# A change to a kernel

A Trainium2 kernel in raw Bass. Each change is traced through the code before it is run; then its result is given, and at the end why.

## The inputs

From the reference program:

~~~python
D_MODEL = 2048
BATCH = 1
SEQ = 256
DEPTH = 1
PLE_DIM = 256
A_HEADS = 16
A_KV_GROUPS = 4
A_REP = A_HEADS // A_KV_GROUPS
HEAD_DIM = 64
A_WIDTH = A_HEADS * HEAD_DIM
A_KV_WIDTH = A_KV_GROUPS * HEAD_DIM
CMP_LEN = 32
CMP_STRIDE = 16
CMP_RATIO = CMP_LEN // CMP_STRIDE
SEL_BLOCK = 64
SEL_TOP_N = 16
WINDOW = 512
Q_BLOCK = 128
FORCE_BONUS = 1000.0
B_WIDTH = D_MODEL // 2
B_GROUPS = 8
B_GROUP_DIM = B_WIDTH // B_GROUPS
B_CHUNK = 128
N_BRANCHES = 2
NEG = -1e30
EPS = 1e-6
IN_SPLITS = [A_WIDTH,
             6 * A_KV_WIDTH,
             3 * A_HEADS,
             A_WIDTH,
             2 * B_WIDTH,
             B_WIDTH,
             N_BRANCHES * D_MODEL]
IN_WIDTH = int(sum(IN_SPLITS))
SPLIT_IDX = [int(c) for c in np.cumsum(IN_SPLITS)[:-1]]
DEPTH_2 = 2
N_META = 16
GRID_W = 64
EPS_2 = 1e-5
N_EVEN = (DEPTH_2 + 1) // 2
N_ODD = DEPTH_2 // 2
SSD_HEAD_DIM = 64
SSD_WIDTH = D_MODEL
SSD_HEADS = SSD_WIDTH // SSD_HEAD_DIM
SSD_GROUPS = 8
SSD_STATE = 128
def setup_inputs(seed=0):
    out = dict(first_inputs(seed))
    for name, value in second_inputs(seed + 1).items():
        if name != "x":
            out[name + "_2"] = value
    return out
def setup_inputs(seed=0):
    import zlib
    import numpy as np
    out = dict(_drawn_inputs(seed))
    spreads = {}
    factors = {'cmp_pe_k': 8.0,
     'cmp_w1_k': 3.673,
     'cmp_w2_k': 3.627,
     'cmp_pe_v': 5.703,
     'ln_v_g': 7.526,
     'ln_v_b': 8.0,
     'sgu_b': 4.974,
     'e_norm_g_2': 3.155,
     'e_conv_b_2': 3.18,
     'e_ssd_norm_g_2': 4.87,
     'e_dw_b_2': 7.323,
     'e_ln_g_2': 8.0,
     'e_ln_b_2': 8.0,
     'o_norm_g_2': 8.0,
     'o_rpb_2': 8.0,
     'final_norm_g_2': 22.166,
     'e_D_2': 37.911}
    for name, (base, spread) in spreads.items():
        noise = np.random.default_rng([zlib.crc32(name.encode()), seed]).standard_normal(out[name].shape)
        drawn = base * np.exp(spread * noise) if base else spread * noise
        out[name] = __import__('jax').numpy.asarray(drawn.astype(out[name].dtype))
    for name, factor in factors.items():
        out[name] = (out[name] * factor).astype(out[name].dtype)
    return out
~~~

## The kernel

This version passes the check below. Parts that the changes do not touch are left out, as marked.

~~~python
from contextlib import ExitStack
import concourse.bass as bass
from concourse import mybir
F = mybir.dt.float32
R = mybir.dt.float32r
ALU = mybir.AluOpType
ACT = mybir.ActivationFunctionType
AX = mybir.AxisListType
ds = bass.ds
P = 128
D = 2048
DT = D // P
S1 = 256
# ... lines 14 to 18 left out
HEADS, GROUPS = 16, 4
# ... lines 20 to 97 left out
def build(nc, A, out):
    with ExitStack() as ctx:
# ... lines 100 to 102 left out
        def S(name):
            if name not in sems:
                sems[name] = ctx.enter_context(nc.semaphore(name))
            return sems[name]
        raw = [sb(f"raw{i}", [P, CH]) for i in range(RING)]
        whi = [sb(f"whi{i}", [P, CH], R) for i in range(2)]
        wlo = [sb(f"wlo{i}", [P, CH], R) for i in range(2)]
        MH = sb("op_hi", [P, DT, T2], R)
        ML = sb("op_lo", [P, DT, T2], R)
        RES = sb("residual", [P, DT, T2])
        PC = sb("param_cols", [P, DT, NROW])
        ident = sb("ident", [P, P])
        ones = sb("ones", [P, P])
        triF = sb("tri_f", [P, P])
        triB = sb("tri_b", [P, P])
        rstd = sb("rstd", [P, T2])
        ms = sb("ms", [P, T2])
        slopes = sb("slopes", [P, HEADS])
        nslopes = sb("nslopes", [P, HEADS])
        gates = sb("gates", [P, 2, 3 * HEADS])
        small = sb("small", [P, 64])
        Dcol = sb("d_cols", [P, DT])
        AN = 20352
        arena = sb("arena", [P, AN])
        ps = ctx.enter_context(nc.psum_tensor("ps", [P, 8, 512], F))
        def ar(off, *dims):
            n = 1
            for d in dims:
                n *= d
            assert off + n <= AN, (off, dims)
            v = arena[:, off:off + n]
            if len(dims) == 1:
                return v
            names = "abcd"[:len(dims)]
            kw = {names[i]: dims[i] for i in range(len(dims))}
            return v.rearrange(f"p ({' '.join(names)}) -> p {' '.join(names)}", **kw)
# ... lines 139 to 145 stand in the diff
        KX = ar(6144, 4, S1)
        SOb = ar(9856, 2, 2, S1)
        PTb = ar(2048, 2, 512)
        DM = ar(19860, 384)
        OA = ar(11392, 8, S1)
        W1 = [ar(6144, CMP_LEN, P), ar(10240, CMP_LEN, P)]
        W2 = [ar(5120, P), ar(5248, P)]
        peT = ar(5376, 2, CMP_LEN)
        KB = ar(18900, CMP_LEN, 2, NC)
        hidN = ar(7424, P)
        GT = ar(7168, S1)
        VCB = [ar(12928, 512), ar(9216, 512)]
        Pc = ar(15424, 2, HEADS, NC)
        PcT = ar(10880, 2, 2, P)
        BC = ar(16416, 2, HEADS, NC)
        MC = ar(16896, 2, HEADS, NC)
        KCD = ar(17376, GROUPS, NC)
        VCN = ar(17440, S1)
        hid = ar(17700, 2, NC)
        dcb = ar(18060, 2, NC)
        dc_i = ar(18100, 2 * NC)
        DMi = ar(18140, 384)
        cmx = ar(18540, 32)
        cz = ar(18580, 32)
        cco = ar(18620, 32)
        ZA = ar(13440, 8, S1)
        UV = ar(15488, 16, S1)
        Vv = ar(17536, 8, S1)
        ZB = ar(7168, 8, S1)
        SQv = ar(9216, 8, S1)
        VN = ar(9216, 2, 8, P)
# ... lines 177 to 180 left out
        GA = ar(2048, 16, S1)
# ... lines 182 to 240 left out
        W_in = A["w_in"][0].rearrange("(t p) n -> p t n", p=P)
        W_ein = A["e_w_in_2"][0].rearrange("(t p) n -> p t n", p=P)
        W_eout = A["e_w_out_2"][0].rearrange("(t p) n -> p t n", p=P)
        W_oin = A["o_w_in_2"][0].rearrange("(t p) n -> p t n", p=P)
        W_oout = A["o_w_out_2"][0].rearrange("(t p) n -> p t n", p=P)
        W_up = {k: A[f"w_up_{k}"][0].rearrange("(t p) n -> p t n", p=P) for k in "ab"}
        W_out = A["w_out"][0].rearrange("(t p) n -> p t n", p=P)
        W_pg = A["w_ple_gate"][0].rearrange("(t p) n -> p t n", p=P)
        W_ple = A["w_ple"][0].rearrange("(t p) n -> p t n", p=P)
# ... lines 250 to 264 left out
        src_ready, mh_ready, ml_ready = S("src_ready"), S("mh_ready"), S("ml_ready")
# ... lines 266 to 296 left out
        def split_hi(act, c, n):
            if c >= CHUNKS:
                return
            if n == 0:
                act.wait_ge(landed[c % RING], 16 * (c // RING + 1))
            if c >= 2:
                same = KIND[c] == KIND[c - 2]
                act.wait_ge(half_done, 2 * c + n - 3 if same else 2 * c - 2)
            nc.scalar.activation(half_view(whi[c % 2], c, n), half_view(raw[c % RING], c, n), ACT.Copy).then_inc(hi_ready, 1)
# ... lines 306 to 312 left out
        def halves(eng, kind, c):
            for n in range(2):
                if kind == "act":
                    split_hi(eng, c, n)
                else:
                    split_lo(eng, kind, c, n)
        def pair_wait(eng, s, j):
            eng.wait_ge(half_done, 2 * (s.c0 + (j + 1) * s.chunks // s.pairs))
        def stream_side(eng, kind, name, evac=None, extra=None, pre=None):
            s = ST[name]
            per = s.chunks // s.pairs
            for i in range(s.chunks):
                if pre is not None:
                    pre(i)
                halves(eng, kind, s.c0 + i + 2)
# ... lines 328 to 333 left out
        def multiply(pe, s, i, n, NT, off=0, tile0=0, need=None):
# ... lines 335 to 341 left out
            for k in range(8):
                t = tile0 + 8 * (i % cpp) + k
                if need is not None and n == 0 and j == 0:
                    g0, groups = SPL[need]
                    per = 8 * cpp // groups
                    if (t - tile0) % per == 0:
                        pe.wait_ge(ml_ready, g0 + (t - tile0) // per + 1)
# ... lines 349 to 356 left out
        def stream_pe(pe, name, NT=S1, off=0, tile0=0, need=None, lo=0, hi=None):
            s = ST[name]
            for i in range(lo, s.chunks if hi is None else hi):
                for n in range(2):
                    multiply(pe, s, i, n, NT, off, tile0, need)
        def narrow(pe, name, n, NT):
            s = ST[name]
            c = s.c0
            pe.wait_ge(acc_free, s.p0 - 1)
            for h in range(2):
                lo_wait(pe, c, h)
            wh = whi[c % 2][:, 0:DT * n].rearrange("p (t n) -> p t n", t=DT)
            wl = wlo[c % 2][:, 0:DT * n].rearrange("p (t n) -> p t n", t=DT)
            o = ps[0:n, 2 * (s.p0 % 2), 0:NT]
            for t in range(DT):
                xh, xl = MH[:, t, 0:NT], ML[:, t, 0:NT]
                nc.tensor.matmul(o, wh[:, t, :], xh, start=(t == 0), stop=False)
                nc.tensor.matmul(o, wh[:, t, :], xl, start=False, stop=False)
                mm = nc.tensor.matmul(o, wl[:, t, :], xh, start=False, stop=(t == DT - 1))
            mm.then_inc(half_done, 2)
        def pairof(par):
            return slice(2 * par, 2 * par + 2)
        def split_op_act(act, name, src, hi, per, free_at=0, only=None):
            g0, n = SPL[name]
            if free_at:
                act.wait_ge(half_done, 2 * free_at)
            for g in range(n) if only is None else [only]:
                act.wait_ge(src_ready, g0 + g + 1)
                nc.scalar.activation(hi(g), src(g), ACT.Copy).then_inc(mh_ready, 1)
        def split_op_dve(dve, name, src, hi, lo, g):
            g0, n = SPL[name]
# ... lines 388 to 395 stand in the diff
        norm_half, norm_ms, norm_rt = S("norm_half"), S("norm_ms"), S("norm_rt")
        NORM = {n: i for i, n in enumerate(["cf"])}
        sq_done, sq_used, sq_total = S("sq_done"), S("sq_used"), S("sq_total")
        def hi_scaled(act, name, src, row, g, free_at):
            g0, _ = SPL[name]
            act.wait_ge(half_done, 2 * free_at)
            act.wait_ge(src_ready, g0 + g + 1)
            for t in range(4 * g, 4 * g + 4):
                x = src(t)
                ins = nc.scalar.activation(MH[:, t, 0:x.shape[-1]], x, ACT.Copy, scale=PC[:, t, row:row + 1])
            ins.then_inc(mh_ready, 1)
        def lo_scaled(dve, name, src, row, g):
            g0, _ = SPL[name]
            dve.wait_ge(mh_ready, g0 + g + 1)
            for t in range(4 * g, 4 * g + 4):
                x = src(t)
                NT = x.shape[-1]
                ins = nc.vector.scalar_tensor_tensor(out=ML[:, t, 0:NT], in0=x, scalar=PC[:, t, row:row + 1],
                                                     in1=MH[:, t, 0:NT].bitcast(F), op0=ALU.mult, op1=ALU.subtract)
            ins.then_inc(ml_ready, 1)
        def square_pair(act, e, j, src):
            if j >= 3:
                act.wait_ge(sq_used, 7 * e + j - 2)
            nc.scalar.activation(SQZ[:, 0 if j == 0 else 1 + j % 2, :, 0:src.shape[-1]], src, ACT.Square).then_inc(sq_done, 1)
        def sum_pair(dve, e, j, NT):
            dve.wait_ge(sq_done, 8 * e + j + 1)
            if j >= 2:
                dve.wait_ge(sq_used, 7 * e + j - 1)
            nc.vector.tensor_tensor(SQZ[:, 0, :, 0:NT], SQZ[:, 0, :, 0:NT], SQZ[:, 1 + j % 2, :, 0:NT], ALU.add).then_inc(sq_used, 1)
        def total_pe(pe, e, bank, NT):
            pe.wait_ge(sq_used, 7 * e + 7)
            for k in range(2):
                mm = nc.tensor.matmul(ps[:, bank, 0:NT], ones[:, :], SQZ[:, 0, k, 0:NT], start=(k == 0), stop=(k == 1))
            mm.then_inc(sq_total, 1)
# ... lines 430 to 439 stand in the diff
            load_chunk(sp_eng, s, 0, raw[s.c0 % RING][:, 0:DT * 48].rearrange("p (t n) -> p t n", t=DT),
                       W_in[:, :, C_GATE:C_ZA])
            for n in ("kvw", "zuz", "merge"):
                load_stream(sp_eng, n)
            s = ST["ple"]
            for i in range(2):
                load_chunk(sp_eng, s, i, raw[(s.c0 + i) % RING][:, :].rearrange("p (t n) -> p t n", t=2),
                           W_ple[:, :, 1024 * i:1024 * i + 1024])
            for n in ("upa", "upb", "out1", "pgate", "gv"):
                load_stream(sp_eng, n)
            s = ST["dt"]
            load_chunk(sp_eng, s, 0, raw[s.c0 % RING][:, 0:DT * 64].rearrange("p (t n) -> p t n", t=DT),
                       W_ein[:, :, E_DT:E_ZB])
            for n in ("gg", "xs", "bc"):
                load_stream(sp_eng, n)
            sp_eng.wait_ge(S("cum_rows_ready"), 2)
            for d in range(2):
                nc.sync.dma_start(cum_dram[d * SH:(d + 1) * SH, :], CF[0:SH, d, :]).then_inc(S("cum_stored"), 16)
            sp_eng.wait_ge(S("cum_stored"), 32)
            sp_eng.wait_ge(S("tri_free"), 1)
            def load_rows(G, hp):
                if G > 0:
                    sp_eng.wait_ge(S("seg_exp"), 4 * G - 2 + 2 * hp)
                src = bass.AP(cum_dram.tensor, G * (4 * T2) + hp * 2 * T2,
                              [[0, P], [SH * T2, 2], [T2, 2], [1, T2]])
                nc.sync.dma_start(ROWS[:, hp], src).then_inc(S(f"rows_landed_{hp}"), 16)
            def rows_after(i):
                if i == 0:
                    load_rows(0, 0)
                    load_rows(0, 1)
                elif 5 <= i <= 18:
# ... lines 471 to 475 left out
            def load_bias(H):
                e = H % 6
                sp_eng.wait_ge(S("bias_used"), max(0, 2 * (H // 2) - 4) + SEED)
                for r in range(2):
                    row = KH - 1 - r
                    src = bass.AP(bias_dram.tensor, H * (GRID * 7 * GRID) + row * GRID,
# ... lines 482 to 494 left out
            def gain_row(i):
                if i == 0:
                    sp_eng.wait_ge(S("n_pv"), SH + SEED)
                    nc.sync.dma_start(FNG, bass.AP(A["final_norm_g_2"].tensor, 0, [[0, P], [1, D]])).then_inc(S("final_g_landed"), 16)
            load_stream(sp_eng, "o3", between=gain_row)
            for half in range(2):
                for tt in range(2):
                    cols = slice(1024 * half, 1024 * half + 1024)
                    sp_eng.wait_ge(S(("out_by_act", "out_by_dve")[tt]), half + 1)
                    nc.sync.dma_start(out[0, P * tt:P * tt + P, cols], onat[:, tt, cols]).then_inc(S("out_stored"), 16)
            sp_eng.wait_ge(S("out_stored"), 4 * 16)
        @block.gpsimd
        def _(pool):
# ... lines 508 to 510 left out
            def one(name, chunks=1):
                for i in range(chunks):
                    halves(pool, "pool", ST[name].c0 + i + 2)
            def diag(t, cmp, step):
                nc.gpsimd.affine_select(out=t[:, :], in_=ones[:, :], compare_op=cmp, fill=0.0, base=0,
                                        pattern=[[step, P]], channel_multiplier=-step).then_inc(S("consts_ready"), 1)
            g.do(nc.gpsimd.memset(ones[:, :], 1.0))
# ... lines 518 to 523 left out
            srcs = [(A[n], r, 1) for n, r in rows]
            srcs += [(A["final_g"].rearrange("(a n) -> a n", a=1), R_FINAL, 1),
                     (A["e_dw_w_2"][0], R_DW, K31),
                     (A["e_conv_w_2"][0].rearrange("k (h n) -> (k h) n", h=2), R_CW, 2 * K5),
                     (A["e_conv_b_2"].rearrange("a (h n) -> (a h) n", h=2), R_CB, 2),
                     (A["meta_tokens_2"], R_META, META)]
            for src, r, n in srcs:
                nc.gpsimd.dma_start(PR[r:r + n, :], src).then_inc(S("params_landed"), 16)
            nc.gpsimd.dma_start(PR[R_LNV:R_LNV + 1, 0:BW], A["ln_v_g"]).then_inc(S("params_landed"), 16)
            nc.gpsimd.dma_start(PR[R_LNV:R_LNV + 1, BW:D], A["ln_v_b"]).then_inc(S("params_landed"), 16)
            halves(pool, "pool", 0)
            halves(pool, "pool", 1)
# ... lines 536 to 540 left out
            def load_w1(j):
# ... lines 542 to 545 left out
                for half in range(2):
                    o = slice(HD * half, HD * (half + 1))
                    nc.gpsimd.dma_start(W1[j][o, :, HD * half:HD * (half + 1)],
                                        A[f"cmp_w1_{nm}"][0].rearrange("l d e -> d l e")).then_inc(S(f"w1_landed_{nm}"), 16)
                    nc.gpsimd.dma_start(W2[j][o, HD * half:HD * (half + 1)], A[f"cmp_w2_{nm}"][0]).then_inc(S(f"w1_landed_{nm}"), 16)
                    nc.gpsimd.dma_start(peT[o, j, :], A[f"cmp_pe_{nm}"][0].rearrange("l d -> d l"),
# ... lines 552 to 581 left out
            pool.sem_inc(S("masks_ready"), 1)
# ... lines 583 to 595 left out
            for half in range(2):
                src = bass.AP(A["e_D_2"].tensor, half, [[0, HD], [2, DT]])
# ... lines 598 to 607 left out
            nc.gpsimd.dma_start(TAB[0:SH, :, 48:48 + 31], A["o_rpb_2"][0][:, KH:KH + 7, :]).then_inc(S("tab_landed"), 16)
# ... lines 609 to 612 left out
            for row in range(7):
                nc.gpsimd.dma_start(bias_dram[:, :, row, :], bass.AP(tab_dram.tensor, row * P + GRID - 1,
# ... lines 615 to 618 left out
            pool.wait_ge(ml_ready, sum(SPL["h3"]))
# ... lines 620 to 632 left out
            for H in range(SH):
                e = H % 6
                pool.wait_ge(S(f"bias_landed_{e}"), 32 * (H // 6) + 32)
                for qt in range(2):
                    b = BIAS[:, e, qt, META:T2].rearrange("p (j c) -> p j c", j=KH)
                    ins = nc.gpsimd.tensor_tensor(b, b, MW.unsqueeze(1).to_broadcast([P, KH, GRID]), ALU.add)
                ins.then_inc(S("bias_ready"), 1)
            side("o3")
        @block.scalar
        def _(act):
            a = Steps(act, S("act_step"))
            def side(name, evac=None, **kw):
                stream_side(act, "act", name, evac, **kw)
            def one(name, chunks=1):
                for i in range(chunks):
                    halves(act, "act", ST[name].c0 + i + 2)
            def tiles(dst, j):
                return dst[:, 2 * j:2 * j + 2, :]
            def copy_to(dst, fn, NT, scale=1.0):
                def evac(j, par):
                    nc.scalar.activation(tiles(dst, j), ps[:, pairof(par), 0:NT], fn,
                                         scale=scale).then_inc(acc_free, 1)
                return evac
            def via_tmp(fn, name, NT):
                def evac(j, par):
                    if TMPC[name] + j >= 2:
                        act.wait_ge(S("tmp_used"), TMPC[name] + j - 1)
                    nc.scalar.activation(TMP[:, par, :, 0:NT], ps[:, pairof(par), 0:NT], fn).then_inc(acc_free, 1)
                return evac
            for tt in range(2):
                act.wait_ge(S(f"x_landed_{tt}"), 16)
# ... lines 664 to 670 stand in the diff
            def hidden_copy(j):
                def extra(i):
                    if i == 2:
                        act.wait_ge(S("hid_turned"), j + 1)
                        if j:
                            act.wait_ge(S("kc_psum"), 1)
                        nc.scalar.activation(hid, ps[:, 4, 256:256 + 2 * NC].rearrange("p (a n) -> p a n", a=2),
# ... lines 678 to 687 stand in the diff
            side("qb", copy_to(qkvT[:, 4:8], ACT.Copy, S1, scale=HD ** -0.5), extra=hidden_copy(0))
            silu_hidden(1)
            side("kvs", copy_to(qkvT[:, 12:16], ACT.Copy, S1), extra=hidden_copy(1))
            one("gate")
            act.wait_ge(half_done, 2 * ST["gate"].end)
            g_ = GT[0:3 * HEADS, :]
            nc.scalar.activation(g_, ps[0:3 * HEADS, 2 * (ST["gate"].p0 % 2), 0:S1], ACT.Sigmoid).then_inc(acc_free, 1)
            act.wait_ge(S("cmp_shifted"), 1)
            nc.scalar.activation(Pc, Pc, ACT.Exp).then_inc(S("cmp_exp"), 1)
            def kvw_extra(i):
                if i == 2:
                    act.wait_ge(S("pct_psum"), 1)
                    nc.scalar.activation(PcT[0:120], ps[0:120, 6, :].rearrange("p (a b n) -> p a b n", a=2, b=2),
                                         ACT.Copy).then_inc(S("pct_ready"), 1)
            side("kvw", copy_to(qkvT[:, 16:20], ACT.Copy, S1), extra=kvw_extra)
            zu = ST["zuz"]
            def zuz_to(j):
                t = 2 * j
                dst = ZA[:, t:t + 2] if t < 8 else UV[:, t - 8:t - 6] if t < 24 else ZB[:, t - 24:t - 22]
                pair_wait(act, zu, j)
                nc.scalar.activation(dst, ps[:, pairof((zu.p0 + j) % 2), 0:S1], ACT.Copy).then_inc(acc_free, 1)
            def attn_exp(U):
                b, n = U % 2, P * (U % 4 // 2 + 1)
                act.wait_ge(S("a_negmax"), U + 1)
                for h in range(2):
                    ins = nc.scalar.activation(SOb[:, b, h, 0:n], SOb[:, b, h, 0:n], ACT.Exp, bias=small[:, 2 * b + h:2 * b + h + 1],
                                               accum_out=small[:, 8 + 2 * b + h:9 + 2 * b + h])
                ins.then_inc(S("a_exp"), 1)
            split_hi(act, zu.c0 + 2, 0)
            for U in range(UNITS):
                split_hi(act, zu.c0 + U + 2, 1)
# ... lines 719 to 729 left out
                split_hi(act, zu.c0 + U + 3, 0)
            nc.scalar.dma_start(WS, A["sgu_w"][0].rearrange("g t s -> t g s")).then_inc(S("sgu_landed"), 16)
            nc.scalar.dma_start(SGB, bass.AP(A["sgu_b"].tensor, 0, [[0, P], [1, BG * P]]).rearrange("p (g t) -> p g t", g=BG)) \
# ... lines 733 to 735 left out
            for m in range(mg.chunks):
# ... lines 737 to 740 left out
                if m == 0:
                    split_hi(act, mg.c0 + 2, 1)
                else:
                    halves(act, "act", mg.c0 + m + 2)
# ... lines 745 to 760 left out
                if m == 5:
                    act.wait_ge(S("factor_ms"), 3)
                    nc.scalar.activation(rstd[:, 0:S1], ms[:, 0:S1], ACT.Sqrt).then_inc(S("factor_rt"), 1)
                if m == 6:
                    act.wait_ge(S("wst_psum"), 2)
                    nc.scalar.dma_start(pnat, A["p"][0, 0].rearrange("(t p) n -> p t n", p=P)).then_inc(S("p_landed"), 16)
# ... lines 767 to 775 left out
            for i in range(2):
# ... lines 777 to 781 left out
                halves(act, "act", s.c0 + i + 2)
# ... lines 783 to 792 left out
            def x1_early(i):
                if i == 15:
                    for gq in range(2):
                        split_op_act(act, "x1", op(RES, S1, off=META), op(MH, S1), 4, ST["out1"].end - 1, only=gq)
            side("out1", pre=x1_early)
            for gq in range(2, 4):
                split_op_act(act, "x1", op(RES, S1, off=META), op(MH, S1), 4, ST["out1"].end, only=gq)
            def pgate(j, par):
                nc.scalar.activation(tiles(G2, j), ps[:, pairof(par), 0:S1], ACT.Sigmoid).then_inc(acc_free, 1)
            def x2_squares(j):
# ... lines 803 to 806 left out
                nc.scalar.activation(SQP[:, slot, 0], RES[:, 2 * j:2 * j + 2, META:T2], ACT.Square)
                for k in range(2):
                    t = 2 * j + k
                    ins = nc.scalar.activation(SQP[:, slot, 1, k], RES[:, t, META:T2], ACT.Square, scale=PC[:, t, R_FINAL:R_FINAL + 1])
                ins.then_inc(S("x2_squared"), 1)
            def h2_hi(gq, free_at):
# ... lines 813 to 817 left out
                for t in range(4 * gq, 4 * gq + 4):
                    ins = nc.scalar.activation(MH[:, t, META:T2], RES[:, t, META:T2], ACT.Copy, scale=FEG[:, t:t + 1])
                ins.then_inc(mh_ready, 1)
            def pgate_pre(i):
                if i == 1:
                    nc.scalar.activation(SQM, RES[:, :, 0:META], ACT.Square).then_inc(S("x2_squared"), 1)
# ... lines 824 to 834 left out
            nc.scalar.dma_start(dtb, bass.AP(A["e_dt_bias_2"].tensor, 0, [[0, P], [1, 2 * SH]])).then_inc(S("dt_params"), 16)
            nc.scalar.dma_start(alog, bass.AP(A["e_A_log_2"].tensor, 0, [[0, P], [1, 2 * SH]])).then_inc(S("dt_params"), 16)
            def r12_roots(i):
                if i == 0:
                    act.wait_ge(S("factor_ms"), 4)
                    nc.scalar.activation(rstd[:, :], rstd[:, :], ACT.Sqrt, scale=1.0 / D)
# ... lines 841 to 907 left out
            split_hi(act, s.c0 + 2, 0)
# ... lines 909 to 911 left out
            split_hi(act, s.c0 + 2, 1)
# ... lines 913 to 917 left out
            for pr in range(2 * SG):
                G = pr // 2
                if pr < 2 * SG - 1:
                    split_hi(act, s.c0 + pr + 3, 0)
# ... lines 922 to 929 left out
                if pr < 2 * SG - 1:
                    split_hi(act, s.c0 + pr + 3, 1)
# ... lines 932 to 964 left out
            def cf_steps(i):
# ... lines 966 to 975 left out
                if i == 5:
                    act.wait_ge(norm_ms, cf + 1)
                    nc.scalar.activation(rstd[:, :], ms[:, :], ACT.Sqrt).then_inc(norm_rt, 1)
# ... lines 979 to 990 left out
            def h3_square(j):
                act.wait_ge(acc_free, ST["ob"].p0 + j + 1)
                square_pair(act, 1, j, tiles(RES, j))
            def h3_hi(gq, free_at):
                hi_scaled(act, "h3", lambda t: RES[:, t, :], R_ONORM, gq, free_at)
# ... lines 996 to 1013 left out
            def v_extra(i):
                if i == 0:
                    act.wait_ge(S("factor_ms"), 6)
                    nc.scalar.activation(rstd[:, :], ms[:, :], ACT.Sqrt).then_inc(S("factor_rt"), 1)
# ... lines 1018 to 1033 left out
            for i in range(SH + 6):
                if i:
                    split_hi(act, kq.c0 + i + 1, 1)
# ... lines 1037 to 1042 left out
                split_hi(act, kq.c0 + i + 2, 0)
            split_hi(act, kq.c0 + SH + 7, 1)
# ... lines 1045 to 1048 left out
            for i in range(SH + 6, SH + 16):
# ... lines 1050 to 1052 left out
                halves(act, "act", kq.c0 + i + 2)
# ... lines 1054 to 1057 left out
            for gq in range(2, 4):
                split_op_act(act, "o3", op(QO, S1), op(MH, S1), 4, z3.end, only=gq)
            def out_squares(j):
                act.wait_ge(S("out_psum"), j + 1)
                for tt in range(2):
                    ins = nc.scalar.activation(SQO[:, j % 2, tt], ps[:, 4 + j % 4, S1 * tt:S1 * tt + S1], ACT.Square,
                                               accum_out=small[:, 32 + 8 * tt + j:33 + 8 * tt + j])
                ins.then_inc(S("out_squared"), 1)
            side("o3", extra=lambda i: out_squares(i // 2 - 1) if i % 2 == 0 and i >= 2 else None)
            out_squares(7)
            act.wait_ge(S("factor_ms"), 7)
            nc.scalar.activation(small[:, 50:52], small[:, 48:50], ACT.Sqrt).then_inc(S("factor_rt"), 1)
            act.wait_ge(S("out_factor"), 1)
            for half in range(2):
                o = onat[:, 0, 1024 * half:1024 * half + 1024]
                nc.scalar.activation(o, o, ACT.Copy, scale=small[:, 52:53]).then_inc(S("out_by_act"), 1)
        @block.vector
        def _(dve):
            v = Steps(dve, S("dve_step"))
            V = nc.vector
            def side(name, evac=None, **kw):
                stream_side(dve, "dve", name, evac, **kw)
            def one(name, chunks=1):
                for i in range(chunks):
                    halves(dve, "dve", ST[name].c0 + i + 2)
            def tl(j, base=0):
                return slice(base + 2 * j, base + 2 * j + 2)
            v.do(V.memset(small[:, :], 0.0))
            v.sync()
            for n in ("n_acc",):
                dve.sem_inc(S(n), SEED)
# ... lines 1089 to 1095 stand in the diff
            def h1_lo(g_):
                dve.wait_ge(mh_ready, g_ + 1)
                V.tensor_tensor(op(ML, S1)(g_), h1_psum(g_), op(MH, S1)(g_).bitcast(F), ALU.subtract).then_inc(ml_ready, 1)
            for tt in range(2):
                dve.wait_ge(S("x_squared"), tt + 1)
                V.tensor_scalar(ms[:, 2 + tt:3 + tt], ms[:, tt:tt + 1], 1.0 / D, EPS1, ALU.mult, ALU.add).then_inc(S("factor_ms"), 1)
                dve.wait_ge(S("factor_rt"), tt + 1)
# ... lines 1103 to 1119 stand in the diff
                    V.tensor_copy(RES[:, 2 * k:2 * k + 2, META:T2],
                                  ps[:, 4 + k % 4, :].rearrange("p (a n) -> p a n", a=2)).then_inc(S("xT_copied"), 1)
                if i == 3:
                    for k in range(4):
                        dve.wait_ge(S("pc_psum"), k + 1)
                        V.tensor_copy(PC[:, 4 * k:4 * k + 4, :],
                                      ps[:, 4 + k, 0:4 * NROW].rearrange("p (a n) -> p a n", a=4)).then_inc(S("pc_ready"), 1)
                    dve.wait_ge(S("pc_ready"), 4)
                    V.tensor_copy(RES[:, :, 0:META], PC[:, :, R_META:NROW])
            def blocks(j):
                dve.wait_ge(S(f"w1_landed_{'kv'[j]}"), 96)
                if j:
                    dve.wait_ge(S("hid_summed"), 1)
                for half in range(2):
                    src = qkvT[:, 8 + 2 * j + half, :]
                    win = bass.AP(src.tensor, src.offset, [src.ap[0], [CMP_STRIDE, NC], [1, CMP_LEN]])
                    ins = V.tensor_tensor(KB[:, :, half, :].rearrange("p l n -> p n l"), win,
                                          peT[:, j:j + 1, :].to_broadcast([P, NC, CMP_LEN]), ALU.add)
                ins.then_inc(S("kb_ready"), 1)
            def key_blocks(i):
                if i == 2:
                    dve.wait_ge(acc_free, ST["qa"].p0)
                    blocks(0)
            def value_blocks(i):
                if i == 0:
                    blocks(1)
            side("kvc", extra=raw_x)
            side("qa", extra=key_blocks)
            side("qb", extra=value_blocks)
            dve.wait_ge(S("kc_psum"), 1)
            for gg in range(GROUPS):
# ... lines 1151 to 1160 left out
            dve.wait_ge(S("masks_ready"), 1)
# ... lines 1162 to 1176 left out
            for i in range(kw.chunks):
                halves(dve, "dve", kw.c0 + i + 2)
# ... lines 1179 to 1232 left out
            for U in range(UNITS):
                if U + 1 < UNITS:
                    attn_soft(U + 1)
                halves(dve, "dve", ST["zuz"].c0 + U + 2)
# ... lines 1237 to 1241 left out
            for m in range(mg.chunks):
# ... lines 1243 to 1246 left out
                halves(dve, "dve", mg.c0 + m + 2)
# ... lines 1248 to 1260 left out
                if m == 5:
                    dve.wait_ge(S("factor_rt"), 3)
                    v.do(V.reciprocal(rstd[:, 0:S1], rstd[:, 0:S1]))
                if m == 6:
                    v.sync()
                    for t in range(8):
                        v.do(V.scalar_tensor_tensor(out=Vv[:, t, :], in0=Vv[:, t, :], scalar=PC[:, t, R_LNV:R_LNV + 1],
                                                    in1=rstd[:, 0:S1], op0=ALU.mult, op1=ALU.mult))
# ... lines 1269 to 1300 left out
            def up_a(j, par):
                g_ = GA[:, tl(j), :]
                V.tensor_tensor(g_, g_, ps[:, pairof(par), 0:S1], ALU.mult).then_inc(acc_free, 1)
# ... lines 1304 to 1316 left out
            halves(dve, "dve", ST["ple"].end + 1)
# ... lines 1318 to 1325 left out
            def add_res(NT, off=0, name=None):
                def evac(j, par):
                    r = RES[:, tl(j), off:off + NT]
# ... lines 1329 to 1335 left out
            def x1_lo(gq):
                split_op_dve(dve, "x1", op(RES, S1, off=META), op(MH, S1), op(ML, S1), gq)
# ... lines 1338 to 1344 left out
            def ple_add(j, par):
# ... lines 1346 to 1349 left out
                V.tensor_tensor(RES[:, t, META:T2], RES[:, t, META:T2], PLEb[:, t, :], ALU.add).then_inc(S("x2_done"), 1)
# ... lines 1351 to 1358 left out
            def h2_lo(gq):
# ... lines 1360 to 1362 left out
                for t in range(4 * gq, 4 * gq + 4):
                    ins = V.scalar_tensor_tensor(out=ML[:, t, META:T2], in0=RES[:, t, META:T2], scalar=FEG[:, t:t + 1],
                                                 in1=MH[:, t, META:T2].bitcast(F), op0=ALU.mult, op1=ALU.subtract)
                ins.then_inc(ml_ready, 1)
            def pgate_pre(i):
                if i == 1:
                    V.tensor_tensor(MEG, RES[:, :, 0:META], PC[:, :, R_ENORM:R_ENORM + 1].to_broadcast([P, DT, META]), ALU.mult)
# ... lines 1370 to 1372 left out
                if i == 5:
                    dve.wait_ge(S("x2_sums"), 1)
                    v.do(V.tensor_reduce(rstd[:, 0:META], ps[:, 5, 0:DT * META].rearrange("p (t c) -> p c t", t=DT), AX.X, ALU.add))
                    v.sync()
                    v.do(V.tensor_scalar(rstd[:, 0:META], rstd[:, 0:META], D * EPS2, None, ALU.add))
# ... lines 1378 to 1388 left out
            def r12(i):
# ... lines 1390 to 1392 left out
                V.scalar_tensor_tensor(out=rstd[:, META:T2], in0=ms[:, META:T2], scalar=D * EPS2, in1=ps[:, 4, S1:2 * S1],
                                       op0=ALU.mult, op1=ALU.add).then_inc(S("factor_ms"), 1)
                dve.wait_ge(S("factor_rt"), 4)
                v.do(V.reciprocal(rstd[:, :], rstd[:, :]))
                v.do(V.reciprocal(ms[:, META:T2], ms[:, META:T2]))
                v.sync()
            def by_r12(dst, j, par):
                return V.tensor_tensor(dst, ps[:, pairof(par), 0:T2], rstd[:, :].unsqueeze(1).to_broadcast([P, 2, T2]), ALU.mult).then_inc(acc_free, 1)
            def gv_evac(j, par):
                by_r12(GU[:, tl(j), :], j, par)
            def gv_extra(i):
                if i == 0:
                    r12(i)
                if i == 2:
                    V.tensor_tensor(H2S[:, :, 0:META], MEG, rstd[:, 0:META].unsqueeze(1).to_broadcast([P, DT, META]), ALU.mult)
                if 3 <= i < 11:
                    for t in (2 * i - 6, 2 * i - 5):
                        ins = V.scalar_tensor_tensor(out=H2S[:, t, META:T2], in0=RES[:, t, META:T2], scalar=FEG[:, t:t + 1], in1=rstd[:, META:T2],
# ... lines 1411 to 1413 left out
                if 8 <= i < 16:
                    for t in (2 * i - 16, 2 * i - 15):
                        v.do(V.scalar_tensor_tensor(out=RES[:, t, META:T2], in0=RES[:, t, META:T2], scalar=PC[:, t, R_FINAL:R_FINAL + 1],
# ... lines 1417 to 1427 left out
            V.tensor_tensor(DTF[0:2 * SH], ps[0:2 * SH, 2 * (ST["dt"].p0 % 2), 0:T2], rstd[0:2 * SH, :], ALU.mult).then_inc(acc_free, 1)
# ... lines 1429 to 1648 left out
            for i in range(15):
                z2_pre(i)
                halves(dve, "dve", s.c0 + i + 2)
# ... lines 1652 to 1663 left out
            halves(dve, "dve", s.end + 1)
# ... lines 1665 to 1673 left out
            def oa_add(j, par):
# ... lines 1675 to 1678 left out
                r = RES[:, tl(j), 0:T2]
# ... lines 1680 to 1686 left out
            def cf_steps(i):
# ... lines 1688 to 1709 left out
                if i == 6:
                    dve.wait_ge(norm_rt, cf + 1)
                    v.do(V.reciprocal(rstd[:, :], rstd[:, :]))
                    v.sync()
                if 7 <= i < 11:
                    for t in range(4 * i - 28, 4 * i - 24):
                        ins = V.scalar_tensor_tensor(out=GU[:, t, :], in0=GU[:, t, :], scalar=PC[:, t, R_LNG:R_LNG + 1], in1=rstd[:, :],
# ... lines 1717 to 1732 left out
            def h3_lo(gq):
                lo_scaled(dve, "h3", lambda t: RES[:, t, :], R_ONORM, gq)
# ... lines 1735 to 1750 left out
            def odd_scale(i):
                if i == 0:
# ... lines 1753 to 1755 left out
                    v.do(V.reciprocal(rstd[:, :], rstd[:, :]))
                    v.sync()
            def scaled(dst, j, p, off, NT, by=1.0):
                V.scalar_tensor_tensor(out=dst[:, tl(j), 0:NT], in0=ps[:, pairof(p % 2), 0:NT], scalar=by,
                                       in1=rstd[:, off:off + NT].unsqueeze(1).to_broadcast([P, 2, NT]),
# ... lines 1761 to 1797 left out
            for i in range(SH + 6):
# ... lines 1799 to 1802 left out
                if i:
                    halves(dve, "dve", kq.c0 + i + 1)
# ... lines 1805 to 1808 left out
            halves(dve, "dve", kq.c0 + SH + 7)
# ... lines 1810 to 1817 left out
            for i in range(SH + 6, SH + 16):
                halves(dve, "dve", kq.c0 + i + 2)
                if i % 2 == 1:
                    odd_evac(i // 2)
                for k in {11: (0, 1), 12: (2, 3), 13: (4,), 14: (5,)}.get(i - SH, ()):
                    gate_o(k)
                if i == SH + 14:
                    for gq in range(2):
                        split_op_dve(dve, "o3", op(QO, S1), op(MH, S1), op(ML, S1), gq)
            for k in (6, 7):
                gate_o(k)
            for gq in range(2, 4):
                split_op_dve(dve, "o3", op(QO, S1), op(MH, S1), op(ML, S1), gq)
            def out_gain(j):
                if j == 0:
                    dve.wait_ge(S("final_g_landed"), 16)
                dve.wait_ge(S("out_squared"), j + 1)
                at = slice(S1 * j, S1 * j + S1)
                V.tensor_tensor(onat[:, :, at], ps[:, 4 + j % 4, :].rearrange("p (a n) -> p a n", a=2),
                                FNG[:, at].unsqueeze(1).to_broadcast([P, 2, S1]), ALU.mult).then_inc(S("out_ready"), 1)
            side("o3", add_res(S1, META), extra=lambda i: out_gain(i // 2 - 2) if i % 2 == 0 and i >= 4 else None)
            out_gain(6)
            dve.wait_ge(S("out_squared"), 8)
            v.do(V.tensor_reduce(small[:, 48:50], small[:, 32:48].rearrange("p (a n) -> p a n", a=2), AX.X, ALU.add))
            v.sync()
            V.tensor_scalar(small[:, 48:50], small[:, 48:50], 1.0 / D, EPS2, ALU.mult, ALU.add).then_inc(S("factor_ms"), 1)
            out_gain(7)
            dve.wait_ge(S("factor_rt"), 7)
            V.reciprocal(small[:, 52:54], small[:, 50:52]).then_inc(S("out_factor"), 1)
            dve.wait_ge(S("out_factor"), 1)
            dve.wait_ge(S("out_ready"), 8)
            for half in range(2):
                o = onat[:, 1, 1024 * half:1024 * half + 1024]
                V.tensor_scalar(o, o, small[:, 53:54], None, ALU.mult).then_inc(S("out_by_dve"), 1)
        @block.tensor
# ... lines 1853 to 1862 stand in the diff
                mm.then_inc(S("h1_psum"), 1)
            def raw_x(i):
                for k in {1: range(0, 4), 2: range(4, 8)}.get(i, ()):
                    if k >= 4:
                        pe.wait_ge(S("xT_copied"), k - 3)
                    for a_ in range(2):
                        for tt in range(2):
                            mm = T.transpose(ps[:, 4 + k % 4, 256 * a_ + P * tt:256 * a_ + P * tt + P],
                                             xnat[:, tt, (2 * k + a_) * P:(2 * k + a_ + 1) * P], ident[:, :])
                    mm.then_inc(S("xT_psum"), 1)
                if i == 3:
                    pe.wait_ge(S("params_landed"), 13 * 16)
                    for k in range(4):
                        pe.wait_ge(S("xT_copied"), 5 + k)
                        for a_ in range(4):
                            mm = T.transpose(ps[:, 4 + k, NROW * a_:NROW * (a_ + 1)], PR[0:NROW, (4 * k + a_) * P:(4 * k + a_ + 1) * P],
                                             ident[0:NROW, 0:NROW])
                        mm.then_inc(S("pc_psum"), 1)
            def hidden(j):
                pe.wait_ge(S("kb_ready"), j + 1)
                for l in range(CMP_LEN):
                    mm = T.matmul(ps[0:2 * NC, 4, 0:P], KB[:, l].rearrange("p a n -> p (a n)"), W1[j][:, l, :],
                                  start=(l == 0), stop=(l == CMP_LEN - 1))
                mm.then_inc(S("hid_summed"), 1)
            def hidden_turn(j):
                pe.wait_ge(S("hid_act"), 2 * j + 1)
                T.transpose(ps[:, 4, 256:256 + 2 * NC], hidN[0:2 * NC, :], ident[0:2 * NC, 0:2 * NC]).then_inc(S("hid_turned"), 1)
            for i in range(4):
                stream_pe(pe, "kvc", need="h1", lo=i, hi=i + 1)
                raw_x(i)
            stream_pe(pe, "qa")
# ... lines 1894 to 1939 left out
            for br in range(2):
                for tt in range(2):
                    for j in range(2):
                        mm = T.transpose(ps[:, 4 + br, 256 * tt + P * j:256 * tt + P * j + P],
                                         qkvT[:, 14 + 4 * br + j, P * tt:P * tt + P], ident[:, :])
# ... lines 1945 to 1997 left out
            for m in range(1, mg.chunks):
# ... lines 1999 to 2006 left out
                if m == 2:
                    pe.wait_ge(S("sgu_act"), 1)
                    for t in range(8):
                        mm = T.matmul(ps[:, 4, 0:S1], ones[:, :], Vv[:, t, :], start=(t == 0), stop=(t == 7))
                    mm.then_inc(S("v_moments"), 1)
                if m == 4:
                    pe.wait_ge(S("sgu_act"), 5)
                    for t in range(8):
                        mm = T.matmul(ps[:, 5, 0:S1], ones[:, :], SQv[:, t, :], start=(t == 0), stop=(t == 7))
# ... lines 2016 to 2031 left out
                if m == 16:
                    pe.wait_ge(S("ob_ready"), 1)
                    pe.wait_ge(S("p_landed"), 16)
                    for k in range(2):
                        for tt in range(2):
                            mm = T.transpose(ps[:, 4, 256 * k + P * tt:256 * k + P * tt + P], pnat[:, tt, P * k:P * k + P], ident[:, :])
                    mm.then_inc(S("pT_psum"), 1)
            s = ST["ple"]
            pe.wait_ge(ml_ready, sum(SPL["p"]))
# ... lines 2041 to 2065 left out
            T.matmul(ps[:, 5, 0:DT * META], ones[:, :], SQM.rearrange("p t c -> p (t c)"), start=True, stop=True).then_inc(S("x2_sums"), 1)
# ... lines 2067 to 2069 left out
            for k in range(2):
                mm = T.matmul(ps[:, 4, :].rearrange("p (a n) -> p a n", a=2), ones[:, :], SQP[:, 0, :, k, :], start=(k == 0), stop=(k == 1))
# ... lines 2072 to 2143 left out
            for i in range(ST["oa"].chunks):
# ... lines 2145 to 2147 left out
                if i == 2:
                    pe.wait_ge(S("conv31_state"), 2)
                    T.matmul(ps[:, 5, 0:T2], ones[:, :], CSUM[:, :], start=True, stop=True).then_inc(S("cf_sum"), 1)
                for g in {5: (0, 1), 7: (2, 3)}.get(i, ()):
                    pe.wait_ge(norm_half, 4 * cf + g + 1)
                    for t in range(2):
                        mm = T.matmul(ps[:, 4, 0:T2], ones[:, :], SQX[:, g % 2, t, :], start=(g == 0 and t == 0), stop=(g == 3 and t == 1))
# ... lines 2155 to 2222 left out
            def out_turn(j):
# ... lines 2224 to 2226 left out
                for tt in range(2):
                    for k in range(2):
                        mm = T.transpose(ps[:, 4 + j % 4, S1 * tt + P * k:S1 * tt + P * k + P],
                                         RES[:, 2 * j + k, META + P * tt:META + P * tt + P], ident[:, :])
# ... lines 2231 to 2236 left out
_INS = ["x", "p", "norm_g", "w_in", "cmp_pe_k", "cmp_w1_k", "cmp_w2_k", "cmp_pe_v", "cmp_w1_v", "cmp_w2_v", "ln_v_g",
# ... lines 2238 to 2255 left out
~~~

## The check

Each version is built for the chip and then run in the instruction-level simulator with its race detector on. The run must end, and the outputs must be finite and agree with the reference within bounds. A version can fail by a data race, a semaphore race, a deadlock, NaN or inf, wrong values, a read of memory that it has not written, or a refusal by the build. The simulator fills memory that was never written with NaN and refuses most reads of bytes that still belong to an earlier tile.

## Change 1, to the kernel above

~~~diff
--- before.py
+++ after.py
@@ -139,7 +139,7 @@
         SQX = ar(16724, 2, 4, T2)
         xnat = ar(14336, 2, D)
         hnat = ar(0, 2, D)
-        NGB = RES[:, 0:8, 0:S1]
+        NGR = RES[0:1, 0:8, 0:S1]
         PR = ar(11392, D)
         qkvT = ar(0, 20, S1)
         Vn = ar(5120, 2, 2, S1)
@@ -388,8 +388,7 @@
             dve.wait_ge(mh_ready, g0 + g + 1)
             nc.vector.tensor_tensor(lo(g), src(g), hi(g).bitcast(F), ALU.subtract).then_inc(ml_ready, 1)
         def h1_psum(g):
-            b = 4 + 2 * (g % 2)
-            return ps[:, b:b + 2, :].rearrange("p b (a n) -> p (b a) n", a=2)
+            return ps[:, 2 * g:2 * g + 2, :].rearrange("p b (a n) -> p (b a) n", a=2)
         def op(t, NT, n=4, tile0=0, off=0):
             return lambda g: t[:, tile0 + n * g:tile0 + n * (g + 1), off:off + NT]
         norm_sq, norm_sqfree = S("norm_sq"), S("norm_sqfree")
@@ -430,10 +429,9 @@
         block = ctx.enter_context(nc.Block())
         @block.sync
         def _(sp_eng):
+            nc.sync.dma_start(NGR, bass.AP(A["norm_g"].tensor, 0, [[0, 1], [S1, 8], [1, S1]])).then_inc(S("norm_g_landed"), 16)
             for tt in range(2):
                 nc.sync.dma_start(xnat[:, tt], A["x"][0, P * tt:P * tt + P, :]).then_inc(S(f"x_landed_{tt}"), 16)
-                if tt == 0:
-                    nc.sync.dma_start(NGB, bass.AP(A["norm_g"].tensor, 0, [[0, P], [S1, 8], [1, S1]])).then_inc(S("norm_g_landed"), 16)
             for n in ("kvc", "qa", "qb", "kvs"):
                 load_stream(sp_eng, n)
             s = ST["gate"]
@@ -664,7 +662,7 @@
                 nc.scalar.activation(hnat[:, tt], xnat[:, tt], ACT.Square, accum_out=ms[:, tt:tt + 1]).then_inc(S("x_squared"), 1)
                 act.wait_ge(S("factor_ms"), tt + 1)
                 nc.scalar.activation(rstd[:, tt:tt + 1], ms[:, 2 + tt:3 + tt], ACT.Sqrt).then_inc(S("factor_rt"), 1)
-            halves(act, "act", 0)
+            split_hi(act, 0, 0)
             def silu_hidden(j):
                 act.wait_ge(S("hid_summed"), j + 1)
                 nc.scalar.activation(hidN[0:2 * NC, :], ps[0:2 * NC, 4, 0:P], ACT.Silu).then_inc(S("hid_act"), 1)
@@ -678,10 +676,10 @@
                                              ACT.Copy).then_inc(S("hid_act"), 1)
                 return extra
             for g_ in range(4):
-                if g_ == 2:
-                    halves(act, "act", 1)
                 act.wait_ge(S("h1_psum"), g_ + 1)
                 nc.scalar.activation(op(MH, S1)(g_), h1_psum(g_), ACT.Copy).then_inc(mh_ready, 1)
+            split_hi(act, 0, 1)
+            halves(act, "act", 1)
             side("kvc", copy_to(qkvT[:, 8:12], ACT.Copy, S1))
             side("qa", copy_to(qkvT[:, 0:4], ACT.Copy, S1, scale=HD ** -0.5))
             silu_hidden(0)
@@ -1089,7 +1087,7 @@
             def h1_scale(tt, g_):
                 ins = V.scalar_tensor_tensor(out=hnat[:, tt, 512 * g_:512 * g_ + 512].rearrange("p (a n) -> p a n", a=2),
                                        in0=xnat[:, tt, 512 * g_:512 * g_ + 512].rearrange("p (a n) -> p a n", a=2),
-                                       scalar=rstd[:, 2 + tt:3 + tt], in1=NGB[:, 2 * g_:2 * g_ + 2, :],
+                                       scalar=rstd[:, 2 + tt:3 + tt], in1=ps[:, 4 + g_, :].rearrange("p (a n) -> p a n", a=2),
                                        op0=ALU.mult, op1=ALU.mult)
                 if tt:
                     ins.then_inc(src_ready, 1)
@@ -1103,17 +1101,13 @@
                 v.do(V.reciprocal(rstd[:, 2 + tt:3 + tt], rstd[:, tt:tt + 1]))
                 v.sync()
                 if tt == 0:
-                    dve.wait_ge(S("norm_g_landed"), 16)
+                    dve.wait_ge(S("norm_g_spread"), 1)
                     for g_ in range(4):
                         h1_scale(0, g_)
-            h1_scale(1, 0)
-            h1_scale(1, 1)
-            h1_lo(0)
-            h1_scale(1, 2)
-            h1_lo(1)
-            h1_scale(1, 3)
-            h1_lo(2)
-            h1_lo(3)
+            for g_ in range(4):
+                h1_scale(1, g_)
+            for g_ in range(4):
+                h1_lo(g_)
             def raw_x(i):
                 for k in {1: range(0, 4), 2: range(4, 8)}.get(i, ()):
                     dve.wait_ge(S("xT_psum"), k + 1)
@@ -1853,10 +1847,14 @@
         def _(pe):
             T = nc.tensor
             pe.wait_ge(S("consts_ready"), 3)
+            pe.wait_ge(S("masks_ready"), 1)
+            pe.wait_ge(S("norm_g_landed"), 16)
+            for g in range(4):
+                mm = T.matmul(ps[:, 4 + g, :], ones[0:1, :], NGR[:, 2 * g:2 * g + 2, :],
+                              start=True, stop=True)
+            mm.then_inc(S("norm_g_spread"), 1)
             for g in range(4):
                 pe.wait_ge(src_ready, g + 1)
-                if g >= 2:
-                    pe.wait_ge(ml_ready, g - 1)
                 for k in range(4):
                     for tt in range(2):
                         mm = T.transpose(h1_psum(g)[:, k, P * tt:P * tt + P], hnat[:, tt, (4 * g + k) * P:(4 * g + k + 1) * P], ident[:, :])
~~~

### Trace

1. The hunks in diff order.
 - NGB (128 rows of RES) becomes NGR = `RES[0:1, 0:8, 0:S1]`, one partition, [1, 8, 256].
 - `h1_psum(g)` moves from banks 4-5 / 6-7 alternating to banks 2g, 2g+1, so g = 0..3 covers banks 0-7.
 - Sync: the gain DMA goes first, onto one partition; `norm_g_landed` still gets 16.
 - Act: `halves(act, "act", 0)` before the h1 loop becomes `split_hi(act, 0, 0)`; half 1 of chunk 0 and all of chunk 1 move after the loop.
 - DVE: `h1_scale` takes in1 from `ps[:, 4 + g_, :]`; the wait becomes `norm_g_spread` ≥ 1; the four scales of tt=1 come before the four `h1_lo`.
 - PE: new waits on `masks_ready` ≥ 1 and `norm_g_landed` ≥ 16, four K=1 matmuls into banks 4-7, an increment of `norm_g_spread`, and the `ml_ready` wait for g >= 2 is removed.

2. NGR and its DMA. The source pattern [[0,1],[256,8],[1,256]] has 2048 elements, and so does the destination. Nothing printed writes RES earlier. The first printed writes into RES are in DVE's `raw_x`: those for k follow `xT_psum` ≥ k+1, which PE increments after the spread matmuls, and the META columns follow `pc_ready` 4. TensorE completes matmuls in program order, so NGR has been consumed by then. This closes.

3. The spread matmul. lhsT is `ones[0:1, :]`, [1,128]; rhs is `NGR[:, 2g:2g+2, :]`, [1, 2, 256]; the output is 512 fp32, exactly one bank. K=1, both operands start at partition 0, both are fp32. Each of banks 4, 5, 6, 7 gets its own start=True. Gain chunk 2g..2g+1 is columns 512g..512g+511, which is what `h1_scale(tt, g_)` needs. The operation has one PSUM input (in1); in0 is SBUF. Legal.

4. Do the transposes overwrite gains still in use? g=0 writes banks 0-1 and g=1 banks 2-3, which hold no gains. g=2 writes banks 4-5 (gains 0, 1) after `src_ready` ≥ 3, so after `h1_scale(1, 2)` completed. g=3 writes banks 6-7 (gains 2, 3) after `src_ready` ≥ 4. The increments come only with tt=1, `if tt: ins.then_inc(src_ready, 1)`, and those follow the tt=0 scales in DVE's FIFO. No bank is shared between PE and DVE at that moment: while g=2 is written, DVE may still run `h1_scale(1, 3)` on bank 7, a different bank. Closed by `pe.wait_ge(src_ready, g + 1)`.

5. The removed `ml_ready` wait: who guards the next writers? Each group has its own banks, so no group reuses another's. For kvc chunk 0, `multiply` waits on `ml_ready` as its tiles pass a group boundary; the first tile needs `ml_ready` ≥ 1, and `h1_lo(0)` waits on `mh_ready`, so banks 0-1 are drained. The value of `cpp` is in lines left out. If a pair takes two chunks of 8 tiles, per = 4, and chunks 0 and 1 wait for 1, 2, 3, 4. `raw_x(1)` then writes banks 4-7 after all four `h1_lo`. Consistent on that reading.

6. The new wait `pe.wait_ge(S("masks_ready"), 1)`: who meets it, and when? The one printed increment is `pool.sem_inc(S("masks_ready"), 1)`, on Pool, after lines 552 to 581. Earlier in the same Pool stream stand `halves(pool, "pool", 0)` and `halves(pool, "pool", 1)`. So the increment comes only after Pool has passed those two calls.

7. Does Pool really block there? The body of `split_lo` (inside lines 306 to 312) is left out. The printed callers settle who owns these chunks. `stream_side` calls `halves(eng, kind, s.c0 + i + 2)`, so its first chunk from kvc is 2, if kvc starts at chunk 0. DVE's printed stream from its start to `side("kvc", extra=raw_x)` contains no `halves` call. Thus the low parts of chunks 0 and 1 can come only from Pool. A low part is raw minus the rounded high part, and the high part in `whi` is written only by ScalarE, with `.then_inc(hi_ready, 1)`. Pool therefore cannot finish chunk 0 before ScalarE has done `split_hi(act, 0, 0)` and `split_hi(act, 0, 1)`, and chunk 1 needs both its halves as well.

8. When does ScalarE reach those? Run by hand.
 - ScalarE, tt=0: squares x, `x_squared` = 1, waits `factor_ms` ≥ 1.
 - DVE, tt=0: `factor_ms` = 1, waits `factor_rt` ≥ 1, met by ScalarE; reciprocals; then `dve.wait_ge(S("norm_g_spread"), 1)`.
 - ScalarE, tt=1: `x_squared` = 2, then `act.wait_ge(S("factor_ms"), tt + 1)`, that is ≥ 2. DVE gives that increment only in its tt=1 trip, behind the `norm_g_spread` wait.
 - PE: `consts_ready` ≥ 3 is met by Pool's diag operations, if those stand ahead of the splits; then `masks_ready` ≥ 1, value 0.
 - Pool: inside `halves(pool, "pool", 0)`, needs `hi_ready` from ScalarE, value 0, because ScalarE has not reached `split_hi(act, 0, 0)`.

9. The ring closes: PE waits for Pool (`masks_ready`), Pool for ScalarE (`hi_ready`), ScalarE for DVE (`factor_ms` 2), DVE for PE (`norm_g_spread`). No member can move. Could the postponed half alone do it? Even if DVE were past its wait, ScalarE would stop at `h1_psum` ≥ 1 before `split_hi(act, 0, 1)`, while PE would need `masks_ready` to produce `h1_psum`, and Pool that very half. A second ring, so both placements of the splits hang.

10. Could the old code have had it too? There DVE waited for `norm_g_landed`, a DMA from Sync, and PE's first waits were `consts_ready` and `src_ready`; no path ran back to Pool's later stream. The ring comes with the added wait. A hidden second increment of `masks_ready` before the splits is conceivable in the left-out Pool lines 508-510 and 518-523, but DVE's later `masks_ready` ≥ 1 guards the mask build of lines 552 to 581, and an early increment would empty that guard.

11. Weighing. The data paths, banks and shapes of the new gain broadcast close. The four-engine wait cycle is met at the very start on every schedule, before any value could go wrong or any race show. The remaining doubt is the unseen `split_lo` and the unseen Pool lines. The forecast is a hang: the simulator stops with PE at `masks_ready`, Pool at `hi_ready`, ScalarE at `factor_ms` and DVE at `norm_g_spread`.

Verdict before the run: it deadlocks (chance of passing: 4 in 100).

### Result

The version deadlocked.

~~~text
DeadlockException: Deadlock detected!
simulate(): machine quiescent with 38 timeline(s) still parked — deadlock:
  core 0 I-1409: parked on SemWait { wait: SyncWait { sync_type: semaphore, id: 160, ant_name: Some("factor_ms"), wait_mode: sem_ge_imm, wait_value: Some(2), wait_reg: None }, receive_overhead_ns: 8 }
  core 0 I-4444: parked on SemWait { wait: SyncWait { sync_type: semaphore, id: 218, ant_name: Some("norm_g_spread"), wait_mode: sem_ge_imm, wait_value: Some(1), wait_reg: None }, receive_overhead_ns: 7 }
[cut]
~~~

## Trying a fix

Steps 8 and 9 found this ring: the message parks `factor_ms` at 2 (ScalarE) and `norm_g_spread` at 1 (DVE); the cut hides the rest. PE's added `masks_ready` wait closes it. The spread needs only `ones`, likely covered by `consts_ready`, and `NGR`, covered by `norm_g_landed`.

~~~diff
--- before.py
+++ after.py
@@ -1848,5 +1848,4 @@
             T = nc.tensor
             pe.wait_ge(S("consts_ready"), 3)
-            pe.wait_ge(S("masks_ready"), 1)
             pe.wait_ge(S("norm_g_landed"), 16)
             for g in range(4):
~~~

PE now waits only for the constants and the gain DMA, so `norm_g_spread` arrives, DVE gives the second `factor_ms`, and ScalarE reaches the splits that Pool needs. The postponed splits close no second ring, because `h1_psum` no longer depends on Pool's splits. The risks are that `consts_ready` does not order the memset of `ones`, or that the unseen `cpp` leaves banks 4-7 unguarded at `raw_x`. Both look small. Chance of passing: 92 in 100.

The patched version passed the check.

The run confirms that deleting the one PE wait ends the deadlock; the patched version was not run on a chip. The patch cures the fault, since PE's first instructions no longer depend on Pool's splits, and gives up nothing of the gain broadcast or the postponed splits. That `consts_ready` covers `ones` rests on left-out Pool lines, as the try said; the race detector raised nothing there. No other printed place needs mending.

## Why change 1 failed

The deciding rule is that a wait whose increment stands, in another engine's in-order stream, behind work that needs, directly or through other engines, something the waiting engine does only after that wait is never met. It comes from the code and the run. Before the change, PE's early waits did not include `masks_ready`, so the same Pool lines closed no ring. A chip would hang too (not run): the Trainium skill's "Debugging Trainium Hangs" names unsatisfiable semaphore waits as a cause.

The trace in hindsight. Steps 6 to 9 are the deciding ones, and they hold. Steps 7 and 8 rested on the left-out `split_lo` for Pool's need of `hi_ready`; step 5's `cpp` was left open and marked so. Step 10's doubt about an earlier hidden `masks_ready` increment is settled against it, since the run stopped and removing the wait let the patched version pass. Step 9's second ring ran through the same wait, so the patched version, which keeps `split_hi(act, 0, 1)` after the h1 loop, does not have it. That pass also bears out steps 2 to 5, for the simulator only.

To carry over. When a change adds a wait to one engine's stream, find the increment's place in the other engine's in-order stream and follow every wait ahead of it back, checking that none needs something that the waiting engine does only after the new wait.
